# A change to a kernel

A Trainium2 kernel in raw Bass. Each change is traced through the code before it is run; then its result is given, and at the end why.

## The inputs

From the reference program:

~~~python
D_MODEL = 1024
BATCH = 1
SEQ = 256
DEPTH = 1
ATT_Q_HEADS = 8
ATT_KV_HEADS = 2
ATT_HEAD_DIM = 64
WINDOW = 128
ATT_BLOCK = 128
GLA_HEADS = 4
GLA_DK = 64
GLA_DV = 128
GLA_GATE_RANK = 16
GLA_GATE_NORMALIZER = 16.0
GLA_CHUNK = 64
N_EXPERTS = 32
TOP_K = 4
D_EXPERT = 1024
SWIGLU_LIMIT = 7.0
SWIGLU_ALPHA = 1.702
MOE_BLOCK = 128
NORM_EPS = 1e-6
ATT_WIDTH = ATT_Q_HEADS * ATT_HEAD_DIM
ATT_KV_WIDTH = ATT_KV_HEADS * ATT_HEAD_DIM
GLA_K_WIDTH = GLA_HEADS * GLA_DK
GLA_V_WIDTH = GLA_HEADS * GLA_DV
MIX_WIDTH = ATT_WIDTH + GLA_V_WIDTH
IN_SPLITS = (ATT_WIDTH, ATT_KV_WIDTH, ATT_KV_WIDTH, GLA_K_WIDTH, GLA_K_WIDTH, GLA_V_WIDTH, GLA_V_WIDTH, GLA_GATE_RANK)
IN_WIDTH = 2 * ATT_WIDTH + 2 * ATT_KV_WIDTH + 2 * GLA_K_WIDTH + 2 * GLA_V_WIDTH + GLA_GATE_RANK - ATT_WIDTH
D_FF = 2816
A_HEADS = 8
A_HEAD_DIM = 64
A_WIDTH = A_HEADS * A_HEAD_DIM
MOBA_BLOCK = 256
MOBA_TOPK = 3
Q_CHUNK = 64
G_GROUPS = 8
G_CHUNK = 128
G_WIDTH = 512
G_GROUP_DIM = G_WIDTH // G_GROUPS
def setup_inputs(seed=0):
    out = dict(first_inputs(seed))
    for name, value in second_inputs(seed + 1).items():
        if name != "x":
            out[name + "_2"] = value
    return out
def setup_inputs(seed=0):
    import zlib
    import numpy as np
    out = dict(_drawn_inputs(seed))
    spreads = {}
    factors = {'g_post_mix': 4.626,
     'g_post_ffn': 8.0,
     'g_gla_norm': 2.715,
     'sinks': 4.359,
     'b_router': 3.606,
     'b_mlp1': 7.807,
     'b_mlp2': 8.0,
     'ffn1_norm_2': 2.792,
     'mix_norm_2': 2.812,
     'gmlp_ln_g_2': 8.0,
     'gmlp_ln_b_2': 45.82,
     'gmlp_b_s_2': 3.798,
     'b_gate_2': 8.0,
     'ffn2_norm_2': 3.149}
    for name, (base, spread) in spreads.items():
        noise = np.random.default_rng([zlib.crc32(name.encode()), seed]).standard_normal(out[name].shape)
        drawn = base * np.exp(spread * noise) if base else spread * noise
        out[name] = __import__('jax').numpy.asarray(drawn.astype(out[name].dtype))
    for name, factor in factors.items():
        out[name] = (out[name] * factor).astype(out[name].dtype)
    return out
~~~

## The kernel

This version passes the check below. Parts that the changes do not touch are left out, as marked.

~~~python
from contextlib import ExitStack
import concourse.bass as bass
from concourse import mybir
F32 = mybir.dt.float32
U32 = mybir.dt.uint32
I32 = mybir.dt.int32
ALU = mybir.AluOpType
ACT = mybir.ActivationFunctionType
AX = mybir.AxisListType
P = 128
S = 256
D = 1024
TT = S // P
KC = D // P
HALF = 512
# ... lines 16 to 18 left out
GH, DK, DV, RANK = 4, 64, 128, 16
# ... lines 20 to 30 left out
SLOTS = 12
N_ADA = 6 * 4
N_MIX1 = N_ADA + 10 + 4
# ... lines 34 to 38 left out
def build(nc, a, out):
    ctx = ExitStack()
    with ctx:
        sb = lambda name, shape, dt=F32: ctx.enter_context(nc.sbuf_tensor(name, shape, dt))
        sem = lambda name: ctx.enter_context(nc.semaphore(name))
        ring = sb("ring", [P, SLOTS, 2048])
        PS = ctx.enter_context(nc.psum_tensor("PS", [P, 8, HALF], F32))
        X = sb("X", [P, TT, D])
        H = sb("H", [P, TT, D])
        HT = sb("HT", [P, KC, S])
        mod = sb("mod", [P, 6, D])
        gains = sb("gains", [P, 4, D])
# ... lines 51 to 56 left out
        before = sb("before", [P, P])
        ones = sb("ones", [P, P])
        iota = sb("iota", [P, S])
        restart = sb("restart", [P, 2 * S])
        jgrid = sb("jgrid", [1, MAXOVER * E])
        jgrid3 = jgrid[:].rearrange("p (j e) -> p j e", e=E)
        scr = sb("scr", [P, 9440])
        def cut(*shape, at, parts=P, of=None):
            n = 1
            for x in shape:
                n *= x
            v = (scr if of is None else of)[0:parts, at:at + n]
            if len(shape) == 1:
                return v
            names = "abcd"[:len(shape)]
            return v.rearrange(f"p ({' '.join(names)}) -> p {' '.join(names)}",
                               **{c: x for c, x in zip(names[1:], shape[1:])})
        modf = mod[:].rearrange("p a b -> p (a b)")
# ... lines 75 to 78 left out
        gqT = cut(2, S, at=1792)
        gkT = cut(2, S, at=2304)
# ... lines 81 to 87 stand in the diff
        gb = cut(8, at=0, of=vec)
        ggn = cut(DV, at=8, of=vec)
        sinkb = cut(4, 2, at=136, of=vec)
        craw = cut(KC, at=144, of=vec)
# ... lines 92 to 99 left out
        k2 = cut(2, S, at=6608)
        q2 = cut(2, S, at=7120)
        st = cut(3, 2, DV, at=7632)
        k2t = cut(TT, 2 * P, at=8400)
        AT0 = cut(2, 4, P, at=0)
        og = cut(2, TT, 2, DV, at=3336)
        sc = cut(2, HALF, at=5584)
        PT = cut(2, HALF, at=6608)
        am = cut(2, 5, 4, at=9400)
        mixT = HT
        q2T = cut(4, S, at=0)
# ... lines 111 to 114 left out
        sc2 = cut(2, HALF, at=5120)
        PT2 = cut(2, HALF, at=6144)
        attT = cut(4, S, at=7168)
# ... lines 118 to 161 left out
        zeros = cut(HALF, at=1536)
        landed = [sem(f"landed{s}") for s in range(SLOTS)]
        weights_used = sem("weights_used")
        over_landed = [sem(f"over_landed{s}") for s in range(SLOTS)]
# ... lines 166 to 176 stand in the diff
        var_ready = sem("var_ready")
        std_ready = sem("std_ready")
        h_ready = sem("h_ready")
        turn_ps = sem("turn_ps")
        turn_act, turn_dve = sem("turn_act"), sem("turn_dve")
        ev1_dve, ev1_act = sem("ev1_dve"), sem("ev1_act")
# ... lines 183 to 190 left out
        s_oev = [sem("s_oev_a"), sem("s_oev_b")]
        gla_pe, gla_dve, gla_act = sem("gla_pe"), sem("gla_dve"), sem("gla_act")
# ... lines 193 to 219 left out
        w_ada, w_in, w_out = kp(a["w_ada"][0]), kp(a["w_in"][0]), kp(a["w_out"][0])
        slot_k2 = lambda n: ring[:, n % SLOTS, :].rearrange("p (k n) -> p k n", k=2)
        slot_k4 = lambda n: ring[:, n % SLOTS, :].rearrange("p (k n) -> p k n", k=4)
        slot_k8 = lambda n: ring[:, n % SLOTS, :].rearrange("p (k n) -> p k n", k=8)
        two_rows = lambda w, j, c0=0: (slot_k2, w[:, 2 * j:2 * j + 2, c0:c0 + D])
# ... lines 225 to 234 stand in the diff
            gates = [(slot_k4, w_g[:, 4 * j:4 * j + 4, s * HALF:(s + 1) * HALF]) for s in range(4) for j in range(2)]
            return [columns(w_in2, 256 * c) for c in range(10)] + gates + \
# ... lines 237 to 244 left out
        def _(sp):
            def load(n, chunk):
                view, src = chunk
# ... lines 248 to 254 stand in the diff
                if j < 8:
                    half, k = j // 4, j % 4
                    src = a["w_mlp1"][0, bass.ds(e, 1), 2 * k * P:(2 * k + 2) * P, half * D:(half + 1) * D]
                else:
                    k = j - 8
                    src = a["w_mlp2"][0, bass.ds(e, 1), 2 * k * P:(2 * k + 2) * P, :]
                return src.rearrange("e (k p) n -> p (e k) n", p=P)
            with sp.Fori(0, E) as e:
                for j in range(N_MOE):
                    n = C_MOE + j
                    sp.wait_ge(weights_used, e * N_MOE + (n - SLOTS + 1))
                    sp.dma_start(slot_k2(n), expert_chunk(e, j)).then_inc(landed[n % SLOTS], 16)
            sp.wait_ge(r_dve, R_LIST)
            n_over = sp.value_load(listi[0:1, 32:33], min_val=0, max_val=MAXOVER)
            with sp.If(n_over > 0):
                sp.wait_ge(weights_used, C_FFN1)
                sp.sem_inc(over_used, SLOTS)
# ... lines 272 to 303 left out
            for t in range(TT):
                sp.wait_ge(x_ver, 5 * TT + t + 1)
                sp.dma_start(out[0, t * P:(t + 1) * P, :], H[:, t, :]).then_inc(stored, 16)
            sp.wait_ge(stored, 16 * TT)
        @block.gpsimd
        def _(pool):
            steps = [0]
            def step(ins):
# ... lines 312 to 331 stand in the diff
                           allow_small_or_imprecise_dtypes=True))
            pool.wait_ge(consts, steps[0])
            def select(t, pattern, op, fill, base, cm):
# ... lines 335 to 340 stand in the diff
            select(glamask[:], [[1, P]], ALU.is_ge, 0.0, 0, -1)
# ... lines 342 to 358 stand in the diff
            pool.dma_start(lnb, row(a["gmlp_ln_b_2"][0])).then_inc(load_mix2, 16)
            pool.dma_start(bsT, a["gmlp_b_s_2"][0].rearrange("g i -> i g"),
                           allow_slow_non_contiguous=True).then_inc(load_mix2, 16)
# ... lines 362 to 367 stand in the diff
        SCB, TPB, OB = 4, 6, 2
        ATTN = [(qT, kT2, lambda b: b // 2, va, lambda b, par: (b // 2) * HD),
                (q2T, k2T, lambda b: b, v2, lambda b, par: (2 * b + par) * HD)]
        SCORES, PROBT = (sc, sc2), (PT, PT2)
        MASKS = ((causal0, window1), (causal0, causal1))
        @block.tensor
# ... lines 374 to 389 stand in the diff
                    for hf in range(2):
                        for k in range(4):
# ... lines 392 to 396 left out
            def cols_out(n, c0, M, bank, off):
                for k in range(KC):
                    mm = pe.matmul(PS[0:M, bank, off:off + S], slot_k8(n)[:, k, c0:c0 + M], HT[:, k, :],
                                   start=(k == 0), stop=(k == KC - 1))
                return mm
# ... lines 402 to 406 left out
            def two_cols(n, bank):
                arrived(n)
                cols_out(n, 0, P, bank, 0)
                cols_out(n, P, P, bank, S).then_inc(weights_used, 1)
            def two_tiles(n, bank):
                arrived(n)
                rows_out(n, 0, S, 0, bank, 0)
                rows_out(n, 0, S, 1, bank, S).then_inc(weights_used, 1)
# ... lines 415 to 424 left out
            def attention(z, fill):
                q, kk, kb, v, vc = ATTN[z]
                def scores(u):
                    n, par, blks = UNITS[u]
                    W = P * (n + 1)
                    if u >= 2:
                        pe.wait_ge(s_sc[z], u - 1)
                    for i, b in enumerate(blks):
                        mm = pe.matmul(PS[:, SCB + u % 2, i * W:(i + 1) * W],
                                       q[par * HD:(par + 1) * HD, b, n * P:(n + 1) * P],
                                       kk[par * HD:(par + 1) * HD, kb(b), 0:W], start=True, stop=True)
                    mm.then_inc(s_ps[z], 1)
                def turn_probs(u):
                    pe.wait_ge(s_p[z], u + 1)
                    if u >= 2:
                        pe.wait_ge(s_tev[z], u - 1)
                    for i in range(4):
                        mm = pe.transpose(PS[:, TPB + u % 2, i * P:(i + 1) * P],
                                          SCORES[z][:, u % 2, i * P:(i + 1) * P], ident[:])
                    mm.then_inc(s_tps[z], 1)
                def values(u):
                    n, par, blks = UNITS[u]
                    pe.wait_ge(s_tev[z], u + 1)
                    for i, b in enumerate(blks):
                        for kt in range(n + 1):
                            at = (i * (n + 1) + kt) * P
                            mm = pe.matmul(PS[par * HD:(par + 1) * HD, OB + b // 2, (b % 2) * S + n * P:(b % 2) * S + (n + 1) * P],
                                           v[:, kt, vc(b, par):vc(b, par) + HD], PROBT[z][:, u % 2, at:at + P],
                                           start=(kt == 0), stop=(kt == n))
                    mm.then_inc(s_o[z], 1)
                scores(0)
                scores(1)
                for u in range(NU):
                    fill(u)
                    turn_probs(u)
                    if u + 2 < NU:
                        scores(u + 2)
                    values(u)
            pe.wait_ge(c_cols, 2)
# ... lines 464 to 495 stand in the diff
                    for b in range(2):
                        mm = pe.matmul(PS[:, 4 + par, (2 * t + b) * P:(2 * t + b + 1) * P],
# ... lines 498 to 510 stand in the diff
                    for par in range(2):
                        mm = pe.matmul(PS[par * DK:(par + 1) * DK, 0 if c % 2 else 7, (2 * (c // 2) + b) * DV:(2 * (c // 2) + b + 1) * DV],
                                       k2t[r0:r0 + CH, c // 2, b * P + par * DK:b * P + (par + 1) * DK],
# ... lines 514 to 521 stand in the diff
                        pe.matmul(PS[:, 1 + par, (2 * t + b) * DV:(2 * t + b + 1) * DV],
                                  AT0[:, par, 2 * t + b, :], gv[:, t, (2 * b + par) * DV:(2 * b + par + 1) * DV],
                                  start=(t == 0 and b == 0), stop=False, skip_group_check=True)
            pe.wait_ge(gla_dve, G_ST)
            for par in range(2):
                for c in range(1, NCH):
                    r0 = (c % 2) * CH
                    for b in range(2):
                        mm = pe.matmul(PS[r0:r0 + CH, 1 + par, (2 * (c // 2) + b) * DV:(2 * (c // 2) + b + 1) * DV],
                                       q2[par * DK:(par + 1) * DK, b, c * CH:(c + 1) * CH],
# ... lines 532 to 537 stand in the diff
                    mm = pe.transpose(PS[:, 6 + h // 2, (h % 2) * S + t * P:(h % 2) * S + (t + 1) * P],
# ... lines 539 to 544 stand in the diff
            for t in range(TT):
                for k in range(KC):
                    mm = pe.matmul(PS[:, 4, t * E:(t + 1) * E], HT[:, k, t * P:(t + 1) * P], wr[:, k, :],
                                   start=(k == 0), stop=(k == KC - 1))
            mm.then_inc(r_pe, 1)
            pe.wait_ge(r_dve, R_SEL)
            pe.matmul(PS[:, 5, 0:E], before[:], Sel[:, 0, :], start=True, stop=True)
# ... lines 552 to 568 left out
            def expert_pass(s, i):
                def chunk(j):
# ... lines 571 to 625 left out
            def ffn(c0, f):
                def chunk(n, i):
# ... lines 628 to 713 left out
        def _(act):
            count = [0]
            def link(ins):
                count[0] += 1
                ins.then_inc(act_step, 1)
                act.wait_ge(act_step, count[0])
            def norm(stage, src):
                for t in range(TT):
                    act.activation(H[:, t, :], src(t), ACT.Square, accum_out=ss[:, t:t + 1]).then_inc(sq_ready, 1)
                act.wait_ge(var_ready, stage + 1)
                act.activation(ss[:], ss[:], ACT.Sqrt).then_inc(std_ready, 1)
            def turned(stage):
                for t in range(TT):
                    act.wait_ge(turn_ps, 4 * stage + 2 * t + 1)
                    act.activation(HT[:, 0:4, t * P:(t + 1) * P], bank4(4 + 2 * t), ACT.Copy).then_inc(turn_act, 1)
            def bank4(b):
# ... lines 730 to 736 stand in the diff
                    act.wait_ge(s_sc[z], u + 1)
                    if z == 0:
                        act.activation(am[:, u % 2, 3, 0:len(blks)], am[:, u % 2, 3, 0:len(blks)], ACT.Exp)
                    for i in range(len(blks)):
                        p = SCORES[z][:, u % 2, i * W:(i + 1) * W]
                        ins = act.activation(p, p, ACT.Exp, bias=am[:, u % 2, 1, i:i + 1], accum_out=am[:, u % 2, 2, i:i + 1])
                    ins.then_inc(s_exp[z], 1)
                def evac(u):
                    act.wait_ge(s_tps[z], u + 1)
                    if u >= 2:
                        act.wait_ge(s_o[z], u - 1)
                    act.activation(PROBT[z][:, u % 2, :], PS[:, TPB + u % 2, :], ACT.Copy).then_inc(s_tev[z], 1)
# ... lines 749 to 771 stand in the diff
            two = lambda v: v.rearrange("p b c j -> p b (c j)")
            for b in range(2):
# ... lines 774 to 779 left out
            act.activation(q1.rearrange("p b s -> p (b s)"), flat(tmp), ACT.Exp, scale=gn)
# ... lines 781 to 796 stand in the diff
            for b in range(2):
                act.activation(mixT[:, 4 + 2 * b:6 + 2 * b, :], bank2(6 + b), ACT.Copy).then_inc(gla_act, 1)
            psum_row = lambda t: PS[:, 2 * t:2 * t + 2, :].rearrange("p a b -> p (a b)")
            act.wait_ge(weights_used, N_MIX1)
            norm(1, psum_row)
            act.wait_ge(x_ver, TT)
            norm(2, lambda t: X[:, t, :])
# ... lines 804 to 809 left out
            def expert_pass(s, i):
# ... lines 811 to 813 left out
                def hidden(h):
                    act.wait_ge(s.aps[h], i + 1)
                    off = 256 * (1 - h)
                    act.activation(aT[:, h].rearrange("p a b -> p (a b)"), PS[:, 7, off:off + 256], ACT.Copy).then_inc(s.at[h], 1)
# ... lines 818 to 837 left out
            def ffn(c0, f):
                def block_of(b, i=None):
                    plus = lambda n, k: n if i is None else i * k + n
                    act.wait_ge(weights_used, plus(up_chunk(c0, b) + 1, 3 * FFN_UNROLL))
                    if FB * f + b:
                        act.wait_ge(ffn_a, plus(FB * f + b, FFN_UNROLL))
                    act.activation(fs.rearrange("p a b -> p (a b)"), PS[:, 4 + 2 * (b % 2), :], ACT.Silu).then_inc(ffn_sg, 1)
# ... lines 845 to 850 left out
            act.wait_ge(x_ver, 2 * TT)
# ... lines 852 to 854 left out
            act.wait_ge(x_ver, 3 * TT)
            norm(5, lambda t: X[:, t, :])
            turned(3)
            for c in range(2):
                act.wait_ge(weights_used, C_MIX2 + 7 + c)
                act.activation(zu[:, :, c * S:(c + 1) * S], bank2(6 + c), ACT.Gelu_apprx_tanh).then_inc(ev2_act, 1)
# ... lines 861 to 867 stand in the diff
            for b in range(2):
                act.activation(wsT[:, 4 * b:4 * b + 4, :], bank4(4 + b), ACT.Copy).then_inc(m2_act, 1)
            act.wait_ge(m2_pe, 3)
            for b in range(2):
                act.activation(gmT[:, 2 * b:2 * b + 2, :], bank2(4 + b), ACT.Copy).then_inc(m2_act, 1)
# ... lines 873 to 876 left out
            act.wait_ge(x_ver, 4 * TT)
# ... lines 878 to 880 left out
            act.wait_ge(x_ver, 5 * TT)
            norm(7, lambda t: X[:, t, :])
        @block.vector
        def _(dve):
            count = [0]
            def link(ins):
                count[0] += 1
                ins.then_inc(dve_step, 1)
                dve.wait_ge(dve_step, count[0])
            def bank4(b):
                return PS[:, b, :].rearrange("p (k n) -> p k n", k=4)
            def bank2(b):
                return PS[:, b, :].rearrange("p (k n) -> p k n", k=2)
            psum_row = lambda t: PS[:, 2 * t:2 * t + 2, :].rearrange("p a b -> p (a b)")
# ... lines 895 to 899 left out
            def norm(stage, gain, shift=None, done=h_ready):
                deviations(stage)
                for t in range(TT):
                    ins = dve.scalar_tensor_tensor(out=H[:, t, :], in0=X[:, t, :], scalar=ss[:, t:t + 1], in1=gain,
                                                   op0=ALU.mult, op1=ALU.mult)
                    if shift is not None:
                        link(ins)
                        ins = dve.tensor_tensor(H[:, t, :], H[:, t, :], shift, ALU.add)
                    ins.then_inc(done, 1)
            def norm_add(stage, gain):
                deviations(stage)
                for t in range(TT):
                    link(dve.scalar_tensor_tensor(out=H[:, t, :], in0=psum_row(t), scalar=ss[:, t:t + 1], in1=gain,
                                                  op0=ALU.mult, op1=ALU.mult))
                    dve.tensor_tensor(X[:, t, :], X[:, t, :], H[:, t, :], ALU.add).then_inc(x_ver, 1)
            def add(scale):
                for t in range(TT):
                    dve.scalar_tensor_tensor(out=X[:, t, :], in0=psum_row(t), scalar=scale, in1=X[:, t, :],
                                             op0=ALU.mult, op1=ALU.add).then_inc(x_ver, 1)
            def turned(stage):
# ... lines 920 to 928 stand in the diff
                    W, nh = P * (n + 1), len(blks)
                    s3 = SCORES[z][:, u % 2, :].rearrange("p (i w) -> p i w", w=W)
                    mask = MASKS[z][n][:].unsqueeze(1).to_broadcast([P, nh, W])
                    mx, neg, _, sink, _ = [am[:, u % 2, x, 0:nh] for x in range(5)]
                    dve.wait_ge(s_ps[z], u + 1)
                    if u >= 2:
                        dve.wait_ge(s_tps[z], u - 1)
                    link(dve.scalar_tensor_tensor(out=s3, in0=PS[:, SCB + u % 2, :].rearrange("p (i w) -> p i w", w=W),
                                                  scalar=HD ** -0.5, in1=mask, op0=ALU.mult, op1=ALU.add))
                    link(dve.tensor_reduce(mx, s3, AX.X, ALU.max))
                    if z == 0:
                        snk = sinkb[:, blks[0]:blks[0] + nh, par]
                        link(dve.tensor_tensor(mx, mx, snk, ALU.max))
                        dve.tensor_tensor(sink, snk, mx, ALU.subtract)
                    dve.tensor_scalar(neg, mx, -1.0, None, ALU.mult).then_inc(s_sc[z], 1)
                def probs(u):
                    n, par, blks = UNITS[u]
                    W, nh = P * (n + 1), len(blks)
                    _, _, sm, sink, inv = [am[:, u % 2, x, 0:nh] for x in range(5)]
                    s3 = SCORES[z][:, u % 2, :].rearrange("p (i w) -> p i w", w=W)
                    dve.wait_ge(s_exp[z], u + 1)
                    if z == 0:
                        link(dve.tensor_tensor(sm, sm, sink, ALU.add))
                    link(dve.reciprocal(inv, sm))
                    dve.tensor_tensor(s3, s3, inv.unsqueeze(2).to_broadcast([P, nh, W]), ALU.mult).then_inc(s_p[z], 1)
                masked(0)
                masked(1)
                for u in range(NU):
                    probs(u)
# ... lines 958 to 973 stand in the diff
            turned(0)
            for c in range(2):
                dve.wait_ge(weights_used, C_IN1 + 1 + c)
                dve.tensor_copy(qT[:, 2 * c:2 * c + 2, :], bank2(c)).then_inc(ev1_dve, 1)
            dve.wait_ge(weights_used, C_IN1 + 3)
            for g in range(KVH):
# ... lines 980 to 992 stand in the diff
            for b in range(2):
                ins = dve.tensor_scalar(two(bc)[:, b, :], PS[:, 4, b * S:(b + 1) * S], gb[:, b:b + 1], 0.0, ALU.add, ALU.min)
            link(ins)
            link(dve.tensor_tensor(flat(tmp), flat(bc), flat(tmp), ALU.subtract))
            link(dve.tensor_tensor_scan(flat(bc), restart[:], flat(tmp), 0.0, ALU.mult, ALU.add))
# ... lines 998 to 1001 left out
            dve.scalar_tensor_tensor(out=one(q1), in0=one(gqT), scalar=DK ** -0.5, in1=one(q1), op0=ALU.mult, op1=ALU.mult)
            dve.tensor_tensor(one(k1), one(gkT), one(k1), ALU.mult).then_inc(gla_dve, 1)
            dve.tensor_tensor(tmp, part(CH - 1), bc, ALU.subtract).then_inc(gla_dve, 1)
            dve.memset(AT0.rearrange("p a b c -> p (a b c)"), 0.0)
            dve.wait_ge(gla_act, 3)
# ... lines 1007 to 1019 stand in the diff
                for b in range(2):
                    src = PS[:, 0 if c % 2 else 7, (2 * (c // 2) + b) * DV:(2 * (c // 2) + b + 1) * DV]
                    ins = dve.scalar_tensor_tensor(out=st[:, c, b, :], in0=st[:, c - 1, b, :], scalar=dec[:, b, c:c + 1],
                                                   in1=src, op0=ALU.mult, op1=ALU.add)
# ... lines 1024 to 1029 stand in the diff
            link(dve.reciprocal(gst, gst))
            for par in range(2):
                for q in range(4):
                    ins = dve.scalar_tensor_tensor(out=og[:, par, q // 2, q % 2, :], in0=PS[:, 1 + par, q * DV:(q + 1) * DV],
                                                   scalar=gst[:, 4 * par + q:4 * par + q + 1], in1=ggn,
                                                   op0=ALU.mult, op1=ALU.mult)
            link(ins)
            for par in range(2):
# ... lines 1038 to 1044 stand in the diff
            link(dve.tensor_tensor(gains[:, 3, :], gains[:, 3, :], mod[:, 5, :], ALU.mult))
            norm_add(1, gains[:, 1, :])
            norm(2, gains[:, 2, :], mod[:, 3, :])
# ... lines 1048 to 1054 left out
            dve.tensor_scalar(ssum[:, 0:2], top8[:, :, 0], -1.0, None, ALU.mult).then_inc(r_dve, 1)
# ... lines 1056 to 1070 left out
            for k in range(TOPK):
                for t in range(TT):
                    ins = dve.scalar_tensor_tensor(out=G[:, t, :], in0=oh[:, t, k, :], scalar=gat[:, t, k:k + 1],
# ... lines 1074 to 1087 left out
            row = lambda v: v[0:1]
# ... lines 1089 to 1133 left out
            def ffn(c0, f):
                def block_of(b, i=None):
                    need = FB * f + b + 1
                    dve.wait_ge(ffn_sg, need if i is None else i * FFN_UNROLL + need)
                    dve.tensor_tensor(fa[:, b % 2].rearrange("p a b -> p (a b)"), fs.rearrange("p a b -> p (a b)"),
                                      PS[:, 5 + 2 * (b % 2), :], ALU.mult).then_inc(ffn_a, 1)
# ... lines 1140 to 1143 left out
                for b in FFN_TAIL:
                    block_of(b)
# ... lines 1146 to 1156 stand in the diff
                dve.tensor_copy(dst[:, 2 * (c % 2):2 * (c % 2) + 2, :], bank2(c)).then_inc(ev2_dve, 1)
            for c in (4, 5):
                dve.wait_ge(weights_used, C_MIX2 + 1 + c)
                dve.tensor_copy(v2[:, :, (c - 4) * S:(c - 3) * S], bank2(c)).then_inc(ev2_dve, 1)
            attention(1, lambda u: None)
# ... lines 1162 to 1169 left out
            dve.tensor_scalar(lnv[:, :, 7], lnv[:, :, 7], EPS, None, ALU.add).then_inc(m2_dve, 1)
# ... lines 1171 to 1174 left out
            for v, op in ((lng, ALU.mult), (lnb, ALU.add)):
                ins = dve.tensor_tensor(zv, zv, v.unsqueeze(1).to_broadcast([P, TT, GW]), op)
# ... lines 1177 to 1180 left out
            for g in range(GG):
                src = PS[:, 6 + g // 4, (g % 4) * P:(g % 4 + 1) * P].rearrange("p (t d) -> p t d", t=TT)
                cols = slice(g * HD, (g + 1) * HD)
                ins = dve.scalar_tensor_tensor(out=gm[:, :, cols], in0=src, scalar=bsT[:, g:g + 1], in1=zu[:, :, cols],
                                               op0=ALU.add, op1=ALU.mult)
            ins.then_inc(m2_dve, 1)
            for s in range(4):
                dve.wait_ge(weights_used, C_GATE2 + 2 * s + 2)
                b = bgate[:, s * HALF:(s + 1) * HALF].unsqueeze(1).to_broadcast([P, TT, HALF])
                dve.tensor_tensor(gt[:, s], PS[:, 2 * (s % 2):2 * (s % 2) + 2, :], b, ALU.add).then_inc(g2_dve, 1)
# ... lines 1191 to 1195 left out
            dve.wait_ge(weights_used, C_BR2 + 2)
            for t in range(TT):
                ins = dve.tensor_tensor(Hn(t), wide_row(0, t), gate_of(0, t), ALU.mult)
            dve.wait_ge(weights_used, C_BR2 + 4)
            for t in range(TT):
                ins = dve.tensor_tensor(gate_of(1, t), wide_row(4, t), gate_of(1, t), ALU.mult)
            link(ins)
            for t in range(TT):
                dve.tensor_tensor(Hn(t), Hn(t), gate_of(1, t), ALU.add).then_inc(h_ready, 1)
            turned(4)
# ... lines 1206 to 1217 stand in the diff
M2_LN, M2_GM = 2, 3
M2_WST, M2_GMT = 3, 5
_INS = ["x", "c", "w_ada", "b_ada", "g_pre_mix", "g_post_mix", "g_pre_ffn", "g_post_ffn", "w_in", "w_gla_gate_up",
        "b_gla_gate", "g_gla_norm", "sinks", "w_out", "w_router", "b_router", "w_mlp1", "b_mlp1", "w_mlp2", "b_mlp2",
        "ffn1_norm_2", "ffn1_w_gate_2", "ffn1_w_up_2", "ffn1_w_down_2", "mix_norm_2", "w_in_2", "gmlp_ln_g_2",
# ... lines 1223 to 1238 left out
~~~

## The check

Each version is built for the chip and then run in the instruction-level simulator with its race detector on. The run must end, and the outputs must be finite and agree with the reference within bounds. A version can fail by a data race, a semaphore race, a deadlock, NaN or inf, wrong values, a read of memory that it has not written, or a refusal by the build. The simulator fills memory that was never written with NaN and refuses most reads of bytes that still belong to an earlier tile. The race detector takes semaphore waits and drains, with what follows from them, as order. Queue order serves between TensorE's matmuls and transposes, except in the row-tile case below; on another engine it does not order a compute instruction's write after an earlier compute instruction's read, whatever the distance. It also counts as data races, when nothing orders them, two engines on one PSUM bank and 32-partition quadrant, reads included; two matmuls from different row tiles of one tiling mode into one bank and quadrant; and two Pool instructions in which different Q7 cores both read or both write the same 16 partitions, the cores being counted from each operand's start partition. A wait on an engine's compute instruction covers its earlier compute instructions. Most reads of SBUF or PSUM bytes last written under another tensor's name are refused, padding included.

## Change 1, to the kernel above

~~~diff
--- before.py
+++ after.py
@@ -81,7 +81,9 @@
         gaT = cut(S, at=2816)[0:RANK, :]
         gup = cut(2 * P, at=3072)[0:RANK, :]
         cT = cut(KC, at=3328)
-        cb = cut(KC, P, at=3336)
+        cb = cut(KC, 32, at=3336)
+        pick = cut(2, P, at=3592)
+        apart = cut(HALF, at=3848)
         gv = cut(TT, GH * DV, at=0, of=Hf)
         gg = cut(TT, GH * DV, at=1024, of=Hf)
         vec = sb("vec", [P, 256])
@@ -166,11 +168,14 @@
         over_used = sem("over_used")
         load_x, load_c, load_small = sem("load_x"), sem("load_c"), sem("load_small")
         load_bada, load_gains, load_gains2 = sem("load_bada"), sem("load_gains"), sem("load_gains2")
+        load_bada2, load_gains1, load_gains3 = sem("load_bada2"), sem("load_gains1"), sem("load_gains3")
         load_moe, load_mix2 = sem("load_moe"), sem("load_mix2")
         consts = sem("consts")
         dve_step = sem("dve_step")
         act_step = sem("act_step")
         c_cols = sem("c_cols")
+        ada_sb = sem("ada_sb")
+        ada_ps = sem("ada_ps")
         ada_ev = sem("ada_ev")
         x_ver = sem("x_ver")
         sq_ready = sem("sq_ready")
@@ -225,10 +230,13 @@
         columns = lambda w, c0, n=256: (slot_k8, w[:, :, c0:c0 + n])
         def chunks_mix1():
             ada = lambda m: [two_rows(w_ada, j, m * D) for j in range(4)]
-            win = [columns(w_in, 256 * c) for c in range(9)] + [columns(w_in, 2304, RANK)]
+            win = [columns(w_in, 256 * c) for c in range(5)] + [columns(w_in, 2304, RANK)] + \
+                [columns(w_in, 256 * c) for c in range(5, 9)]
             return ada(0) + ada(1) + win + ada(2) + ada(3) + ada(4) + ada(5) + \
                 [two_rows(w_out, j) for j in range(4)]
         C_IN1, C_OUT1 = 8, N_MIX1 - 4
+        ADA_CHUNK = (0, 4, 18, 22, 26, 30)
+        ADA_BANKS = ((1, 2), (3, 5), (3, 2), (3, 2), (3, 2), (3, 0))
         def chunks_mix2():
             w_in2, w_g, w_o = kp(a["w_in_2"][0]), kp(a["w_gate_2"][0]), kp(a["w_out_2"][0])
             wa, wg = kp(a["w_branch_attn_2"][0]), kp(a["w_branch_gmlp_2"][0])
@@ -248,7 +256,6 @@
                 if n >= SLOTS:
                     sp.wait_ge(weights_used, n - SLOTS + 1)
                 sp.dma_start(view(n)[:, :, 0:src.shape[2]], src).then_inc(landed[n % SLOTS], 16)
-            sp.dma_start(X[:], a["x"][0].rearrange("(t p) n -> p t n", p=P)).then_inc(load_x, 16)
             for n, c in enumerate(chunks_mix1()):
                 load(n, c)
             def expert_chunk(e, j):
@@ -312,20 +319,15 @@
                 ins.then_inc(consts, 1)
                 steps[0] += 1
             row = lambda v: v.partition_broadcast(P)
-            pool.dma_start(craw, a["c"].rearrange("o (k p) -> p (o k)", p=P),
-                           allow_slow_non_contiguous=True).then_inc(load_c, 16)
-            for m in range(6):
-                pool.dma_start(mod[:, m, :], row(a["b_ada"][0, m * D:(m + 1) * D])).then_inc(load_bada, 16)
-            for m, g in enumerate(("g_pre_mix", "g_post_mix", "g_pre_ffn", "g_post_ffn")):
-                pool.dma_start(gains[:, m, :], row(a[g][0])).then_inc(load_gains, 16)
             pool.dma_start(gb[:, 0:2], a["b_gla_gate"].rearrange("o (k p) -> p (o k)", p=P),
                            allow_slow_non_contiguous=True).then_inc(load_small, 16)
             pool.dma_start(ggn, row(a["g_gla_norm"][0])).then_inc(load_small, 16)
             pool.dma_start(vec[:, 136:144], row(a["sinks"][0])).then_inc(load_small, 16)
             pool.dma_start(brt, row(a["b_router"][0])).then_inc(load_small, 16)
             pool.dma_start(gup, a["w_gla_gate_up"][0]).then_inc(load_small, 16)
+            step(pool.memset(pick, 0.0))
             for m, v in ((ident, 0.0), (causal0, 0.0), (window1, 0.0), (causal1, 0.0), (glamask, 1.0),
-                         (before, 1.0), (ones, 1.0), (restart, 1.0)):
+                         (before, 1.0), (restart, 1.0)):
                 step(pool.memset(m[:], v))
             step(pool.iota(iota[:], [[1, S]], base=0, channel_multiplier=0, allow_small_or_imprecise_dtypes=True))
             step(pool.iota(jgrid[:], [[1, MAXOVER], [0, E]], base=0, channel_multiplier=0,
@@ -335,6 +337,8 @@
                 step(pool.affine_select(out=t, in_=t, compare_op=op, fill=fill, base=base,
                                         pattern=pattern, channel_multiplier=cm))
             select(ident[:], [[-1, P]], ALU.not_equal, 1.0, 0, 1)
+            for h in range(2):
+                select(pick[:, h, :], [[0, P]], ALU.not_equal, 1.0, -32 * h, 1)
             select(causal0[:], [[-1, P]], ALU.is_ge, NEG, 0, 1)
             select(window1[:], [[-1, S]], ALU.is_ge, NEG, P, 1)
             select(causal1[:], [[-1, S]], ALU.is_ge, NEG, P, 1)
@@ -342,17 +346,23 @@
             select(before[:], [[1, P]], ALU.is_gt, 0.0, 0, -1)
             pool.wait_ge(consts, steps[0])
             select(window1[:], [[1, S]], ALU.is_gt, NEG, 0, -1)
+            for h in range(2):
+                select(pick[:, h, :], [[0, P]], ALU.not_equal, 1.0, -(64 + 32 * h), 1)
             select(glamask[:, CH:P], [[0, CH]], ALU.is_ge, 0.0, -CH, 1)
             step(pool.memset(restart[:].rearrange("p (c j) -> p c j", j=CH)[:, :, 0:1], 0.0))
             assert steps[0] == N_CONST
-            pool.wait_ge(weights_used, N_MIX1)
+            pool.wait_ge(weights_used, 8)
+            for m in range(2, 6):
+                pool.dma_start(mod[:, m, :], row(a["b_ada"][0, m * D:(m + 1) * D])).then_inc(load_bada2, 16)
+            for m, g in ((1, "g_post_mix"), (2, "g_pre_ffn"), (3, "g_post_ffn")):
+                pool.dma_start(gains[:, m, :], row(a[g][0])).then_inc(load_gains1, 16)
+            pool.wait_ge(gla_pe, 6)
             pool.dma_start(wr, kp(a["w_router"][0])).then_inc(load_moe, 16)
             pool.dma_start(b1, a["b_mlp1"][0]).then_inc(load_moe, 16)
             pool.dma_start(b2, a["b_mlp2"][0]).then_inc(load_moe, 16)
-            pool.wait_ge(x_ver, 2 * TT)
-            for m, g in enumerate(("ffn1_norm_2", "mix_norm_2", "ffn2_norm_2")):
+            pool.wait_ge(h_ready, 2 * TT)
+            for m, g in ((1, "ffn1_norm_2"), (2, "mix_norm_2")):
                 pool.dma_start(gains[:, m, :], row(a[g][0])).then_inc(load_gains2, 16)
-            pool.dma_start(gains[:, 3, :], row(a["final_norm_2"])).then_inc(load_gains2, 16)
             pool.dma_start(wsr, a["gmlp_w_s_2"][0].rearrange("g i j -> i g j")).then_inc(load_mix2, 16)
             pool.dma_start(bgate, row(a["b_gate_2"][0])).then_inc(load_mix2, 16)
             pool.dma_start(lng, row(a["gmlp_ln_g_2"][0])).then_inc(load_mix2, 16)
@@ -362,6 +372,10 @@
             pool.wait_ge(load_mix2, 5 * 16)
             pool.affine_select(out=wsr, in_=wsr, compare_op=ALU.is_ge, fill=0.0, base=0,
                                pattern=[[0, GG], [-1, P]], channel_multiplier=1).then_inc(m2_pool, 1)
+            pool.wait_ge(x_ver, 3 * TT)
+            for m, g in ((3, "ffn2_norm_2"), (0, "final_norm_2")):
+                src = a[g][0] if m == 3 else a[g]
+                pool.dma_start(gains[:, m, :], row(src)).then_inc(load_gains3, 16)
         UNITS = [(0, 0, (0, 1, 2, 3)), (0, 1, (0, 1, 2, 3)),
                  (1, 0, (0, 1)), (1, 0, (2, 3)), (1, 1, (0, 1)), (1, 1, (2, 3))]
         NU = len(UNITS)
@@ -374,16 +388,20 @@
         def _(pe):
             def arrived(n):
                 pe.wait_ge(landed[n % SLOTS], 16 * (n // SLOTS + 1))
-            def ada_part(m, n0):
-                if m:
-                    pe.wait_ge(ada_ev, m)
+            def ada_part(m, bank):
                 for j in range(4):
-                    arrived(n0 + j)
+                    n = ADA_CHUNK[m] + j
+                    arrived(n)
                     for k in range(2):
                         for h in range(2):
-                            mm = pe.matmul(PS[:, h, :], cb[:, 2 * j + k, :], slot_k2(n0 + j)[:, k, h * HALF:(h + 1) * HALF],
-                                           start=(j == 0 and k == 0), stop=(j == 3 and k == 1))
+                            g = 32 * (2 * k + h)
+                            mm = pe.matmul(PS[g:g + 32, bank, :], cb[:, 2 * j + k, :],
+                                           slot_k2(n)[:, k, h * HALF:(h + 1) * HALF], start=(j == 0), stop=(j == 3))
                     mm.then_inc(weights_used, 1)
+            def ada_sum(m, banks):
+                pe.wait_ge(ada_sb, m + 1)
+                for h in range(2):
+                    pe.matmul(PS[:, banks[h], :], pick[:, h, :], apart, start=True, stop=True).then_inc(ada_ps, 1)
             def turn(stage):
                 for t in range(TT):
                     pe.wait_ge(h_ready, TT * stage + t + 1)
@@ -464,32 +482,39 @@
             ada_part(0, 0)
             ada_part(1, 4)
             pe.wait_ge(consts, N_CONST)
+            ada_sum(0, ADA_BANKS[0])
+            ada_sum(1, ADA_BANKS[1])
             turn(0)
+            pe.wait_ge(ada_ev, 4)
             two_cols(C_IN1 + 0, 0)
             two_cols(C_IN1 + 1, 1)
             arrived(C_IN1 + 2)
-            pe.wait_ge(ada_ev, 2)
             cols_out(C_IN1 + 2, 0, P, 2, 0)
             rows_out(C_IN1 + 2, P, P, 0, 2, S)
             rows_out(C_IN1 + 2, P, P, 1, 2, S + P).then_inc(weights_used, 1)
-            two_cols(C_IN1 + 3, 3)
-            two_cols(C_IN1 + 4, 4)
-            two_tiles(C_IN1 + 5, 5)
-            two_tiles(C_IN1 + 6, 6)
-            two_tiles(C_IN1 + 7, 7)
-            pe.wait_ge(ev1_dve, 1)
-            two_tiles(C_IN1 + 8, 0)
-            arrived(C_IN1 + 9)
-            pe.wait_ge(ev1_dve, 2)
-            cols_out(C_IN1 + 9, 0, RANK, 1, 0).then_inc(weights_used, 1)
+            pe.wait_ge(ev1_dve, 3)
+            def project(u):
+                if u == 2:
+                    pe.wait_ge(ev1_dve, 4)
+                    arrived(C_IN1 + 5)
+                    cols_out(C_IN1 + 5, 0, RANK, 0, 0).then_inc(weights_used, 1)
+                elif u < 2:
+                    two_cols(C_IN1 + 3 + u, u)
+                else:
+                    if u < 5:
+                        pe.wait_ge(ev1_dve, u + 2)
+                    else:
+                        pe.wait_ge(ev1_act, u - 4)
+                    two_tiles(C_IN1 + 3 + u, u % 2)
+            attention(0, project)
+            project(6)
+            pe.wait_ge(load_small, 5 * 16)
             pe.wait_ge(ev1_dve, 6)
-            pe.wait_ge(ev1_act, 4)
-            attention(0, lambda u: ada_part(2 + u // 2, 18 + 4 * (u // 2)) if u in (0, 2, 4) else None)
-            pe.wait_ge(load_small, 5 * 16)
+            pe.wait_ge(s_oev[0], 2)
             for b in range(2):
                 mm = pe.matmul(PS[:, 4, b * S:(b + 1) * S], gup[:, b * P:(b + 1) * P], gaT, start=True, stop=True)
             mm.then_inc(gla_pe, 1)
-            ada_part(5, 30)
+            ada_part(2, 3)
             pe.wait_ge(gla_dve, G_QK)
             for t in range(TT):
                 for par in range(2):
@@ -498,13 +523,20 @@
                                        k1[par * DK:(par + 1) * DK, b, t * P:(t + 1) * P],
                                        q1[par * DK:(par + 1) * DK, b, t * P:(t + 1) * P], start=True, stop=True)
             mm.then_inc(gla_pe, 1)
+            ada_sum(2, ADA_BANKS[2])
+            pe.wait_ge(ada_ev, 5)
+            ada_part(3, 3)
             pe.wait_ge(gla_dve, G_K2)
             for t in range(TT):
                 for b in range(2):
                     mm = pe.transpose(PS[:, 6, (2 * t + b) * P:(2 * t + b + 1) * P], k2[:, b, t * P:(t + 1) * P], ident[:])
             mm.then_inc(gla_pe, 1)
+            pe.wait_ge(ada_ev, 6)
+            ada_sum(3, ADA_BANKS[3])
+            pe.wait_ge(ada_ev, 7)
+            ada_part(4, 3)
             pe.wait_ge(gla_act, A_K2T)
-            pe.wait_ge(ada_ev, 6)
+            pe.wait_ge(ev1_act, 4)
             for c in range(NCH - 1):
                 r0 = (c % 2) * CH
                 for b in range(2):
@@ -514,8 +546,10 @@
                                        gv[r0:r0 + CH, c // 2, (2 * b + par) * DV:(2 * b + par + 1) * DV],
                                        start=True, stop=True)
             mm.then_inc(gla_pe, 1)
+            pe.wait_ge(ada_ev, 8)
+            ada_sum(4, ADA_BANKS[4])
             pe.wait_ge(gla_dve, G_AT)
-            pe.wait_ge(s_oev[0], 2)
+            pe.wait_ge(ada_ev, 10)
             for par in range(2):
                 for t in range(TT):
                     for b in range(2):
@@ -532,6 +566,8 @@
                                        st[par * DK:(par + 1) * DK, c - 1, b, :],
                                        start=False, stop=(c == NCH - 1), skip_group_check=True)
             mm.then_inc(gla_pe, 1)
+            ada_part(5, 3)
+            ada_sum(5, ADA_BANKS[5])
             pe.wait_ge(gla_dve, G_OG)
             for h in range(GH):
                 for t in range(TT):
@@ -539,6 +575,7 @@
                                       og[:, h % 2, t, h // 2, :], ident[:])
             mm.then_inc(gla_pe, 1)
             pe.wait_ge(gla_act, A_MIXT)
+            pe.wait_ge(ada_ev, 12)
             wide(C_OUT1, 4, mixT, 0)
             turn(1)
             pe.wait_ge(load_moe, 3 * 16)
@@ -730,7 +767,7 @@
                 return PS[:, b, :].rearrange("p (k n) -> p k n", k=4)
             def bank2(b):
                 return PS[:, b, :].rearrange("p (k n) -> p k n", k=2)
-            def attention(z, dst):
+            def attention(z, dst, fill):
                 def exps(u):
                     n, par, blks = UNITS[u]
                     W = P * (n + 1)
@@ -749,23 +786,42 @@
                 exps(0)
                 for u in range(1, NU):
                     exps(u)
+                    if u - 1 in (3, 4):
+                        fill(u - 1)
                     evac(u - 1)
                 evac(NU - 1)
+                fill(5)
                 act.wait_ge(s_o[z], NU)
+                fill(6)
                 for b in range(2):
                     act.activation(dst[:, 2 * b:2 * b + 2, :], bank2(OB + b), ACT.Copy).then_inc(s_oev[z], 1)
+            def ada(m, bank):
+                act.wait_ge(weights_used, ADA_CHUNK[m] + 4)
+                if m:
+                    act.wait_ge(ada_ps, 2 * m)
+                act.activation(apart, PS[:, bank, :], ACT.Copy).then_inc(ada_sb, 1)
+            row = lambda v: v.partition_broadcast(P)
+            act.dma_start(craw, a["c"].rearrange("o (k p) -> p (o k)", p=P),
+                          allow_slow_non_contiguous=True).then_inc(load_c, 16)
+            act.dma_start(X[:], a["x"][0].rearrange("(t p) n -> p t n", p=P)).then_inc(load_x, 16)
+            for m in range(2):
+                act.dma_start(mod[:, m, :], row(a["b_ada"][0, m * D:(m + 1) * D])).then_inc(load_bada, 16)
+            act.dma_start(gains[:, 0, :], row(a["g_pre_mix"][0])).then_inc(load_gains, 16)
             act.wait_ge(load_c, 16)
             act.activation(cT, craw, ACT.Silu).then_inc(c_cols, 1)
+            ada(0, 0)
+            ada(1, 4)
             act.wait_ge(load_x, 16)
             norm(0, lambda t: X[:, t, :])
             turned(0)
-            for c in range(2):
-                act.wait_ge(weights_used, C_IN1 + 6 + c)
-                act.activation(gv[:, :, c * S:(c + 1) * S], bank2(5 + c), ACT.Copy).then_inc(ev1_act, 1)
-            for c in range(2):
-                act.wait_ge(weights_used, C_IN1 + 8 + c)
-                act.activation(gg[:, :, c * S:(c + 1) * S], bank2((7, 0)[c]), ACT.Silu).then_inc(ev1_act, 1)
-            attention(0, mixT)
+            def project(u):
+                act.wait_ge(weights_used, C_IN1 + 4 + u)
+                c = (u - 3) % 2
+                if u in (3, 4):
+                    act.activation(gv[:, :, c * S:(c + 1) * S], bank2(u % 2), ACT.Copy).then_inc(ev1_act, 1)
+                elif u in (5, 6):
+                    act.activation(gg[:, :, c * S:(c + 1) * S], bank2(u % 2), ACT.Silu).then_inc(ev1_act, 1)
+            attention(0, mixT, project)
             act.wait_ge(gla_pe, 1)
             act.wait_ge(load_small, 5 * 16)
             flat = lambda v: v.rearrange("p b c j -> p (b c j)")
@@ -781,16 +837,20 @@
             act.activation(k1.rearrange("p b s -> p (b s)"), flat(tmp), ACT.Exp, scale=-gn).then_inc(gla_act, 1)
             act.activation(q2.rearrange("p b s -> p (b s)"), flat(bc), ACT.Exp, scale=gn)
             act.activation(dec, bc[:, :, :, CH - 1], ACT.Exp, scale=gn).then_inc(gla_act, 1)
+            ada(2, 3)
             act.wait_ge(gla_dve, 3)
             act.activation(k2.rearrange("p b s -> p (b s)"), flat(tmp), ACT.Exp, scale=gn).then_inc(gla_act, 1)
+            ada(3, 3)
             act.wait_ge(gla_pe, 3)
             act.activation(k2t.rearrange("p t c -> p (t c)"), PS[:, 6, :], ACT.Copy).then_inc(gla_act, 1)
+            ada(4, 3)
             act.wait_ge(gla_pe, 5)
             for par in range(2):
                 for q in range(4):
                     ins = act.activation(og[:, par, q // 2, q % 2, :], PS[:, 1 + par, q * DV:(q + 1) * DV], ACT.Square,
                                          accum_out=gst[:, 4 * par + q:4 * par + q + 1])
             ins.then_inc(gla_act, 1)
+            ada(5, 3)
             act.wait_ge(gla_dve, G_VAR)
             act.activation(gst, gst, ACT.Sqrt).then_inc(gla_act, 1)
             act.wait_ge(gla_pe, 6)
@@ -861,7 +921,7 @@
             for c in range(2):
                 act.wait_ge(weights_used, C_MIX2 + 9 + c)
                 act.activation(zv[:, :, c * S:(c + 1) * S], bank2(c), ACT.Gelu_apprx_tanh).then_inc(ev2_act, 1)
-            attention(1, attT)
+            attention(1, attT, lambda u: None)
             act.wait_ge(m2_dve, 1)
             act.activation(lnv[:, :, 7], lnv[:, :, 7], ACT.Sqrt).then_inc(m2_act, 1)
             act.wait_ge(m2_pe, 1)
@@ -920,9 +980,11 @@
                 for t in range(TT):
                     dve.wait_ge(turn_ps, 4 * stage + 2 * t + 2)
                     dve.tensor_copy(HT[:, 4:8, t * P:(t + 1) * P], bank4(5 + 2 * t)).then_inc(turn_dve, 1)
-            def ada(m, chunk):
-                dve.wait_ge(weights_used, chunk + 4)
-                dve.tensor_tensor(mod[:, m, :], psum_row(0), mod[:, m, :], ALU.add).then_inc(ada_ev, 1)
+            def ada(m):
+                for h in range(2):
+                    dve.wait_ge(ada_ps, 2 * m + h + 1)
+                    half = mod[:, m, h * HALF:(h + 1) * HALF]
+                    dve.tensor_tensor(half, PS[:, ADA_BANKS[m][h], :], half, ALU.add).then_inc(ada_ev, 1)
             def attention(z, fill):
                 def masked(u):
                     n, par, blks = UNITS[u]
@@ -958,16 +1020,16 @@
                     if u + 2 < NU:
                         masked(u + 2)
                     fill(u)
-            dve.wait_ge(consts, N_CONST)
+            link(dve.memset(ones[:], 1.0))
             dve.wait_ge(c_cols, 1)
             for k in range(KC):
-                ins = dve.tensor_scalar(cb[:, k, :], ones[:], cT[:, k:k + 1], None, ALU.mult)
+                ins = dve.tensor_scalar(cb[:, k, :], ones[:, 0:32], cT[:, k:k + 1], None, ALU.mult)
             ins.then_inc(c_cols, 1)
-            dve.wait_ge(load_bada, 6 * 16)
-            dve.wait_ge(load_gains, 4 * 16)
-            ada(0, 0)
-            ada(1, 4)
-            dve.wait_ge(ada_ev, 2)
+            dve.wait_ge(load_bada, 2 * 16)
+            dve.wait_ge(load_gains, 16)
+            ada(0)
+            ada(1)
+            dve.wait_ge(ada_ev, 4)
             link(dve.scalar_tensor_tensor(out=gains[:, 0, :], in0=mod[:, 1, :], scalar=1.0, in1=gains[:, 0, :],
                                           op0=ALU.add, op1=ALU.mult))
             norm(0, gains[:, 0, :], mod[:, 0, :])
@@ -980,13 +1042,16 @@
                 for half in range(2):
                     dve.tensor_copy(kT2[half * HD:(half + 1) * HD, g, :], PS[g * HD:(g + 1) * HD, 2, 0:S])
             dve.tensor_copy(va, PS[:, 2, S:2 * S].rearrange("p (t n) -> p t n", t=TT)).then_inc(ev1_dve, 1)
-            for c, dst in ((3, gqT), (4, gkT)):
-                dve.wait_ge(weights_used, C_IN1 + 1 + c)
-                dve.tensor_copy(dst, bank2(c)).then_inc(ev1_dve, 1)
-            dve.wait_ge(weights_used, C_IN1 + 10)
-            dve.tensor_copy(gaT, PS[0:RANK, 1, 0:S]).then_inc(ev1_dve, 1)
             dve.wait_ge(load_small, 5 * 16)
-            attention(0, lambda u: ada(2 + u // 2, 18 + 4 * (u // 2)) if u in (0, 2, 4) else None)
+            dve.wait_ge(consts, N_CONST)
+            def project(u):
+                if u < 3:
+                    dve.wait_ge(weights_used, C_IN1 + 4 + u)
+                if u < 2:
+                    dve.tensor_copy((gqT, gkT)[u], bank2(u)).then_inc(ev1_dve, 1)
+                elif u == 2:
+                    dve.tensor_copy(gaT, PS[0:RANK, 0, 0:S]).then_inc(ev1_dve, 1)
+            attention(0, project)
             flat = lambda v: v.rearrange("p b c j -> p (b c j)")
             two = lambda v: v.rearrange("p b c j -> p b (c j)")
             dve.wait_ge(gla_act, 1)
@@ -1007,13 +1072,15 @@
             dve.scalar_tensor_tensor(out=one(q2), in0=one(gqT), scalar=DK ** -0.5, in1=one(q2), op0=ALU.mult, op1=ALU.mult)
             dve.wait_ge(gla_act, 4)
             dve.tensor_tensor(one(k2), one(gkT), one(k2), ALU.mult).then_inc(gla_dve, 1)
-            ada(5, 30)
+            dve.wait_ge(load_bada2, 4 * 16)
+            ada(2)
             dve.wait_ge(gla_dve, G_K2)
             dve.wait_ge(gla_pe, 2)
             mask = glamask[:].bitcast(U32).unsqueeze(1).to_broadcast([P, 4, P])
             for par in range(2):
                 ins = dve.copy_predicated(AT0[:, par], mask, bank4(4 + par))
             ins.then_inc(gla_dve, 1)
+            ada(3)
             dve.wait_ge(gla_pe, 4)
             link(dve.tensor_copy(st[:, 0].rearrange("p a b -> p (a b)"), PS[:, 7, 0:2 * DV]))
             for c in (1, 2):
@@ -1024,6 +1091,7 @@
                 if c == 1:
                     link(ins)
             ins.then_inc(gla_dve, 1)
+            ada(4)
             dve.wait_ge(gla_act, 6)
             dve.tensor_scalar(gst, gst, 1.0 / DV, EPS, ALU.mult, ALU.add).then_inc(gla_dve, 1)
             dve.wait_ge(gla_act, 7)
@@ -1038,7 +1106,9 @@
                 gate = gg.rearrange("p t (b a v) -> p a t b v", a=2, b=2)[:, par]
                 ins = dve.tensor_tensor(og[:, par], og[:, par], gate, ALU.mult)
             ins.then_inc(gla_dve, 1)
-            dve.wait_ge(ada_ev, 6)
+            ada(5)
+            dve.wait_ge(ada_ev, 12)
+            dve.wait_ge(load_gains1, 3 * 16)
             dve.tensor_tensor(gains[:, 1, :], gains[:, 1, :], mod[:, 2, :], ALU.mult)
             dve.scalar_tensor_tensor(out=gains[:, 2, :], in0=mod[:, 4, :], scalar=1.0, in1=gains[:, 2, :],
                                      op0=ALU.add, op1=ALU.mult)
@@ -1146,11 +1216,11 @@
                 dve.wait_ge(weights_used, c0 + 3 * FB)
                 add(0.5)
             dve.memset(zeros, 0.0)
-            dve.wait_ge(load_gains2, 4 * 16)
-            norm(4, gains[:, 0, :])
+            dve.wait_ge(load_gains2, 2 * 16)
+            norm(4, gains[:, 1, :])
             turned(2)
             ffn(C_FFN1, 0)
-            norm(5, gains[:, 1, :])
+            norm(5, gains[:, 2, :])
             turned(3)
             for c, dst in enumerate((q2T, q2T, k2T, k2T)):
                 dve.wait_ge(weights_used, C_MIX2 + 1 + c)
@@ -1206,12 +1276,13 @@
             dve.wait_ge(weights_used, C_OUT2 + 4)
             add(1.0)
             dve.memset(zeros, 0.0)
-            norm(6, gains[:, 2, :])
+            dve.wait_ge(load_gains3, 2 * 16)
+            norm(6, gains[:, 3, :])
             turned(5)
             ffn(C_FFN2, 1)
-            norm(7, gains[:, 3, :], done=x_ver)
+            norm(7, gains[:, 0, :], done=x_ver)
     return nc
-N_CONST = 19
+N_CONST = 23
 G_QK, G_K2, G_AT, G_ST, G_VAR, G_OG = 2, 4, 5, 6, 7, 8
 A_K2T, A_MIXT = 5, 9
 R_SEL, R_RANK, R_LIST = 2, 3, 4
~~~

### Trace

1. Hunks in order.
 - `cb` shrinks to 8x32 at `scr` 3336; `pick` and `apart` are new cuts at 3592 and 3848.
 - New semaphores: `load_bada2`, `load_gains1`, `load_gains3`, `ada_sb`, `ada_ps`.
 - The `RANK` column chunk moves to slot position 13. `ADA_CHUNK` and `ADA_BANKS` are added. The X load leaves SP.
 - Pool: early loads are split, `pick` is built, and later loads get new waits.
 - PE: `ada_part` uses four 32-column groups in one bank, and `ada_sum` adds them through `pick`. Projections become the attention filler; modulation parts 2 to 5 move into the GLA section.
 - ACT: takes the early loads, copies partial sums to `apart`, and evacuates `gv` and `gg` inside attention.
 - DVE: `ada(m)` works in halves, `ones` is set here, `project` is the filler, and the gains are permuted.
 - `N_CONST` becomes 23.

2. Is the split sum right? Group `g = 32 * (2 * k + h)` gives partitions 0, 32, 64, 96 for (k,h) = (0,0), (0,1), (1,0), (1,1). Each accumulates j = 0..3 with `start=(j == 0)`. The groups lie in different quadrants of the bank, and `first_mm` clears bits per bank and quadrant, so they do not disturb each other. `pick[:, h, :]` is 1 at rows 32h and 64+32h, so the sum takes both k groups of half h. The arithmetic holds.

3. Does `N_CONST` count? The opening memsets were 8: `ones` leaves and `pick` enters, still 8. Two plus two selects are added, and 19 + 4 = 23. The second pair of selects follows `pool.wait_ge(consts, steps[0])`, so it sees the first pair. PE reads `pick` only after `pe.wait_ge(consts, N_CONST)`.

4. `ones` and `cb`: `link(dve.memset(ones[:], 1.0))` precedes the read of `ones[:, 0:32]`; PE waits `c_cols` 2. The shape [P,32] is a legal stationary operand.

5. Start of the modulation. `ada_part(0, 0)` writes bank 0 (`weights_used` 4) and `ada_part(1, 4)` writes bank 4 (8). ACT `ada(0, 0)` waits 4, copies, and sets `ada_sb` to 1. `ada_sum(0)` writes banks 1 and 2, taking `ada_ps` to 2. ACT `ada(1, 4)` waits 8 and `ada_ps` 2 before it rewrites `apart`. `ada_sum(1)` waits `ada_sb` 2 and writes banks 3 and 5. `turn(0)` waits `h_ready`, which DVE raises after `ada_ev` 4, so bank 5 has been read; bank 4 was released by `ada_sb` 2.

6. Projection chunks. Chunks 8, 9, 10 bring `weights_used` to 11. `project(u)` consumes chunk 11+u: 11, 12, 13 (`RANK`), 14, 15, 16, and 17 for u = 6. DVE and ACT wait 12+u, the count after that chunk. Banks alternate as u % 2. PE waits `ev1_dve` 4 at u=2, 5 at u=3, 6 at u=4, then `ev1_act` 1 at u=5 and 2 at u=6. Each is the evacuation of the bank's previous holder.

7. Can attention lock up? PE at u=4 needs `ev1_dve` 6, from DVE `project(2)` after `masked(4)`. That needs `scores(4)`, issued by PE in trip 2. PE at u=5 needs `ev1_act` 1, from ACT `fill(3)` after `exps(4)`, which needs only `masked(4)`. At u=6, `ev1_act` 2 comes after `exps(5)`; its scores were issued in trip 3. ACT `fill(6)` needs 18, given by PE's `project(6)`, which needs no later ACT step. No cycle. Also `mixT` is `HT`, and ACT writes it only after `fill(6)` has waited for count 18, past all HT reads of the projections.

8. Parts 2, 3, 4 in the GLA section. `ada_part(2, 3)` follows `pe.wait_ge(s_oev[0], 2)`, so bank 3 is free. `ada_sum(2)` waits `ada_sb` 3 and uses banks 3 and 2. `ada_part(3, 3)` waits `ada_ev` 5, the half read from bank 3. `ada_sum(3)` waits 6 for bank 2. `ada_part(4, 3)` waits 7, and `ada_sum(4)` waits 8. PE waits 10 before the output matmuls in banks 1 and 2. ACT rewrites `apart` only behind `act.wait_ge(ada_ps, 2 * m)`. On DVE, `ada(2)` follows the waits for `gla_act` 4 and `load_bada2`, and `ada(3)` and `ada(4)` follow the waits for `gla_pe` 2 and 4, which PE raises before it waits for the `ada_ev` counts of those two. No cycle here either.

9. Part 5: who owns the bytes of `cb` at that time? `og = cut(2, TT, 2, DV, at=3336)` has 2x2x2x128 = 1024 floats, 3336 to 4360. `cb` is 3336 to 3592, `pick` 3592 to 3848, `apart` 3848 to 4360. All three lie inside `og`, in the same tensor `scr`.

10. The order at `og`'s first write. On PE the output matmuls end with `mm.then_inc(gla_pe, 1)`, the fifth increment (gates, AT, k2 transposes, states, outputs). Right after comes `ada_part(5, 3)`, whose stationary operand is `cb[:, 2 * j + k, :]`, then `ada_sum(5)`, which reads `pick` and `apart`. On ACT, `ada(4,3)` is followed by `act.wait_ge(gla_pe, 5)` and eight Square activations into `og[:, par, ...]`. For par = 0, q = 0 and 1 they cover 3336 to 3592, exactly `cb`; q = 2 and 3 cover `pick`.

11. Does a line close it? The wait for `gla_pe` 5 covers only instructions up to that increment, and `ada_part(5)` is issued after it. ACT's wait for `weights_used` 34 sits in `ada(5, 3)`, after the Squares. PE has no wait on ACT in `ada_part(5)`; `arrived(n)` is about the ring. So ACT's writes and PE's reads of `cb` are unordered. In the old code `ada_part(5, 30)` stood before the AT matmuls, ahead of `gla_pe` 5, which protected the same overlay.

12. Further consequences. `pick` is overwritten by squares before or during `ada_sum(5)`, so the modulation row 5 sum would be wrong as well. DVE's `og` writes for par = 1 after `gla_act` 7 hit `apart` while `ada_sum(5)` may read it; DVE's wait for `ada_ps` 11 comes only in `ada(5)`, later.

13. Remaining places. `gains[1]` and `gains[2]` reload after `h_ready` 2*TT, past their last reads in `norm_add(1)` and `norm(2)`. Rows 3 and 0 reload after `x_ver` 3*TT. The placement of `wr`, `b1`, `b2` is in omitted lines, so the earlier `gla_pe` 6 wait cannot be judged.

14. Weighing. No earlier hang was found on the printed lines. The unordered ACT write of `og` against the PE read of `cb` exists on every schedule, since no semaphore joins them; corrupted values follow behind it. The expected first failure is a data race in `scr` 3336 to 3592.

Verdict before the run: it fails with a data race (chance of passing: 4 in 100).

### Result

The version failed with a data race.

~~~text
RaceCondition: Single-core race (core 0)
WRITE(scr) without proper synchronization with prior op READ(scr) which is PE instruction #378, but this WRITE is only synchronized with PE instructions through #376.
Prior Instruction I-1168 :  PE Matmult out=[dt.float32@PS_set+132608:[[4096, 32], [1, 512]]] in=[dt.float32@ring_set+12800:[[24576, 128], [1, 512]], dt.float32@scr_set+3336:[[9440, 128], [1, 32]]] start_tensor_calc=True stop_tensor_calc=False tile_size=(128, 32) tile_position=(0, 32) 
Current Instruction I-2835 : ACT Activation wait:S[gla_pe]>=5 out=[dt.float32@scr_set+3336:[[9440, 128], [1, 128]], dt.float32@vec_set+192:[[256, 128], [1, 1]]] in=[dt.float32@PS_set+512:[[4096, 128], [1, 128]], 0, 1, 0] func=ActivationFunctionType.Square 
~~~

## Trying a fix

Steps 9 to 11 found it: PE #378 reads `cb` at `scr` 3336 in `ada_part(5, 3)`, past #376, the last covered by ACT's `gla_pe` 5 wait. `og` must leave `cb`, `pick` and `apart`; `gqT` and `gkT`, 1792 to 2816, are dead then.

~~~diff
--- before.py
+++ after.py
@@ -105,5 +105,5 @@
         k2t = cut(TT, 2 * P, at=8400)
         AT0 = cut(2, 4, P, at=0)
-        og = cut(2, TT, 2, DV, at=3336)
+        og = cut(2, TT, 2, DV, at=1792)
         sc = cut(2, HALF, at=5584)
         PT = cut(2, HALF, at=6608)
~~~

`og` needs 1024 floats and gets exactly `gqT` plus `gkT`. Their last printed DVE reads end by `gla_dve` 4, which PE waits for before raising `gla_pe` 5. `AT0` ends at 1024 and `gaT` starts at 2816, so neither is touched. The main risk is a second fault behind the first: the earlier loads of `wr`, `b1`, `b2` and the second layer's constants go to left-out places. Chance of passing: 77 in 100.

The patched version passed the check.

The pass confirms that moving `og` clears the race; it was not run on a chip. The patch cures the fault by taking `og` off `cb`, `pick` and `apart`, adds no wait and gives up nothing of the change. The forecast's worry about `wr`, `b1`, `b2` and the later constants rested on left-out lines, and no fault showed there. That `gqT` and `gkT` are dead by then is read from printed lines only. No other printed place shows the same slip.

## Why change 1 failed

The deciding rule is the check's stated one: a wait on an engine's compute instruction covers its earlier compute instructions, and so not later ones. In the kernel before the change, `ada_part(5, 30)` stood before the AT matmuls, so the `gla_pe` 5 wait covered its reads.

A chip would be harmed. The Trainium skill's architecture page has engines running in parallel, ordered only by semaphores. Moreover, ACT issues the Squares over `pick` before the `apart` copy that `ada_sum(5)` waits for, so that sum would use a spoilt `pick` (not run).

The trace in hindsight. The forecast was right, and by the real cause. Step 11 decided it, on the ranges that steps 9 and 10 had exactly. Step 1 is wrong in one item: modulation part 5 does not move into the GLA section, since `ada_part(5, 30)` already stood there; it moves later within that section, from before the AT matmuls to after the output matmuls.

Step 12 holds but is too loose in "before or during `ada_sum(5)`": only "before" can happen. ACT issues all eight Squares before `ada(5, 3)` raises `ada_sb` to 6, and `ada_sum(5)` waits for 6, so the Squares on `pick` always come before it. Step 12's other hazard, DVE writing `og` over `apart`, stands. The patched version has neither, since its `og` ends at 2816, below all three buffers.

The pass also settles, in the simulator, steps 7 and 8 on lock-up and step 13's open doubt about `wr`, `b1` and `b2`, which rested on left-out lines.

To carry over. When a change moves reads of a scratch buffer later on their engine, list every other name laid over those bytes and check that the wait of each writer meant to come after the moved reads covers them, not just the work that used to follow them, or give that writer other bytes.
